# A change to a kernel

A Trainium2 kernel in raw Bass. Each change is traced through the code before it is run; then its result is given, and at the end why.

## The inputs

From the reference program:

~~~python
D_MODEL = 1024
BATCH = 1
SEQ = 1024
DEPTH = 2
N_EVEN = (DEPTH + 1) // 2
N_ODD = DEPTH // 2
LRU_WIDTH = 512
LRU_BLOCKS = 8
LRU_BLOCK = LRU_WIDTH // LRU_BLOCKS
LRU_CONV = 4
LRU_C = 8.0
MLA_HEADS = 8
Q_LORA = 256
KV_LORA = 128
QK_NOPE = 64
QK_ROPE = 32
V_HEAD = 64
ROPE_THETA = 10000.0
Q_BLOCK = 128
EVEN_IN = 2 * LRU_WIDTH + Q_LORA + KV_LORA + QK_ROPE
EVEN_MIX = LRU_WIDTH + MLA_HEADS * V_HEAD
M_HEADS = 4
M_QK = 128
M_V = 256
M_CHUNK = 64
GATE_CAP = 15.0
ODD_IN = 2 * M_HEADS * M_QK + 2 * M_HEADS * M_V + 2 * M_HEADS
ODD_MIX = M_HEADS * M_V
D_FF = 2816
FFN_CONV = 3
EPS = 1e-6
kernel_name = "hybrid_rglru_mla_mlstm_convffn"
~~~

The reference program's inputs, by name, type and shape:

~~~text
x: float32 [1, 1024, 1024]
positions: int32 [1, 1024]
e_norm_g: float32 [1, 1024]
e_w_in: float32 [1, 1024, 1440]
e_lru_conv_w: float32 [1, 4, 512]
e_lru_conv_b: float32 [1, 512]
e_lru_w_a: float32 [1, 8, 64, 64]
e_lru_b_a: float32 [1, 8, 64]
e_lru_w_x: float32 [1, 8, 64, 64]
e_lru_b_x: float32 [1, 8, 64]
e_lru_lambda: float32 [1, 512]
e_q_norm_g: float32 [1, 256]
e_w_qb: float32 [1, 256, 768]
e_kv_norm_g: float32 [1, 128]
e_w_kvb: float32 [1, 128, 1024]
e_w_out: float32 [1, 1024, 1024]
o_norm_g: float32 [1, 1024]
o_w_in: float32 [1, 1024, 3080]
o_b_igate: float32 [1, 4]
o_b_fgate: float32 [1, 4]
o_out_norm_g: float32 [1, 1024]
o_w_out: float32 [1, 1024, 1024]
f_norm_g: float32 [2, 1024]
f_w_up: float32 [2, 1024, 5632]
f_conv_w: float32 [2, 3, 5632]
f_conv_b: float32 [2, 5632]
f_w_down: float32 [2, 2816, 1024]
final_norm_g: float32 [1024]
~~~

## The kernel

This version passes the check below. Parts that the changes do not touch are left out, as marked.

~~~python
from contextlib import ExitStack
import numpy as np
import concourse.bass as bass
from concourse import mybir
ALU = mybir.AluOpType
ACT = mybir.ActivationFunctionType
F32 = mybir.dt.float32
F32R = mybir.dt.float32r
I32 = mybir.dt.int32
AX_X = mybir.AxisListType.X
P = 128
D = 1024
S = 1024
HALF = 512
KT = D // P
TT = S // P
EPS = 1e-6
LRU_W = 512
LRU_T = LRU_W // P
Q_LORA = 256
KV_LORA = 128
HEADS = 8
NOPE, ROPE, VH = 64, 32, 64
QK = NOPE + ROPE
QK_SCALE = float(QK) ** -0.5
MH, MQK, MV = 4, 128, 256
MVA = MV + 2
GATE_CAP = 15.0
D_FF = 2816
FT = D_FF // P
FG = FT // 2
RING = 4
STAGE = 2
# ... lines 34 to 40 left out
TILES = T_FFN1 + 3 * FT
# ... lines 42 to 48 left out
NPAR = _n
C_ID, C_ONE, C_TRI, C_MASKQ, C_MASKS, C_ROPE = 0, P, 2 * P, 3 * P, 4 * P, 5 * P
NCON = 5 * P + 8
TWO_PI = 2.0 * np.pi
# ... lines 53 to 55 left out
MAGIC = 12582912.0
SIN_MAX = 3.1415925
BIG = 1e30
class Chain:
    def __init__(self, eng, sem):
        self.eng, self.sem, self.n, self.shift = eng, sem, 0, 0
    def link(self, ins):
        ins.then_inc(self.sem, 1)
        self.n += 1
        self.eng.wait_ge(self.sem, self.shift + self.n)
    def add(self, ins):
        ins.then_inc(self.sem, 1)
        self.n += 1
        return self.n
    def wait(self, n):
        self.eng.wait_ge(self.sem, self.shift + n)
    def enter(self, i, per):
        self.shift, self.start, self.per = i * per, self.n, per
    def leave(self, count):
        assert self.n - self.start == self.per, (self.n - self.start, self.per)
        self.n += self.per * (count - 1)
        self.shift = 0
def build(nc, wt, xt, pos, par, con, wqb, wkvb, wlru, wg, spill, out, upto=4):
    with ExitStack() as ctx:
        def psum(name, shape):
            return ctx.enter_context(nc.psum_tensor(name, shape, F32))
        sems = {}
        def sem(name):
            if name not in sems:
                sems[name] = ctx.enter_context(nc.semaphore(name))
            return sems[name]
        base = -(-nc.sbuf_base // 32) * 32
        room = (nc.sbuf_usable_end - base) // 32 * 32 - 32
        ctx.enter_context(nc.sbuf_tensor("arena", [P, room // 4], F32))
        KB = 1024
        def at(name, off, shape, dt=F32):
            size = int(np.prod(shape[1:])) * 4
            assert off + size <= room, (name, off, size, room)
            return nc.alloc_sbuf_tensor_at(name, shape, dt, offset=base + off)
# ... lines 95 to 100 left out
        cons = at("cons", c0, [P, NCON])
# ... lines 102 to 127 left out
        qh = at("qh", sh + 16 * KB, [P, 2, S])
        kh = at("kh", sh + 24 * KB, [P, 2, S])
        rt1 = at("rt1", sh + 32 * KB, [P, S])
        rt2 = at("rt2", sh + 36 * KB + 32, [P, S])
        x0 = sh + 41 * KB
        lat = at("lat", x0, [P, 3, S])
        posi = at("posi", x0, [P, S], I32)
        kpe = at("kpe", x0 + 12 * KB, [P, S])
        tab = at("tab", x0 + 16 * KB, [P, S])
# ... lines 137 to 139 left out
        wkvb_s = at("wkvb_s", x0 + 28 * KB, [P, 1024])
        wh = at("wh", x0 + 32 * KB, [P, 2, 3 * P])
        hid_hi = at("hid_hi", sh + 32 * KB, [P, 2, S], F32R)
        hid_lo = at("hid_lo", sh + 40 * KB, [P, 2, S], F32R)
# ... lines 144 to 150 left out
        kT = at("kT", q1 + 16 * KB, [P, MH, S])
        sigo = at("sigo", q1, [P, 2, HALF])
        m1 = q1 + 32 * KB
        cst = at("cst", m1, [P, MH, MVA])
# ... lines 155 to 177 left out
        assert nw + 15 * KB + 512 + MH * MV * 4 <= sh
        ident = cons[:, C_ID:C_ID + P]
        ones = cons[:, C_ONE:C_ONE + P]
        tri = cons[:, C_TRI:C_TRI + P]
        maskq = cons[:, C_MASKQ:C_MASKQ + P]
        masks = cons[:, C_MASKS:C_MASKS + P]
        std, rstd = small[:, 0:8], small[:, 8:16]
        eps = small[:, 16:17]
        lcoef, lexp = small[:, 20:24], small[:, 80:84]
        l0, l1, l2, l3 = small[:, 24:28], small[:, 28:32], small[:, 32:36], small[:, 36:40]
        nmax, rsum, rinv = small[:, 40:42], small[:, 84:88], small[:, 44:46]
        mss, mden, mrd, mt2, msd, mrs, msc = (small[:, 48 + 4 * n:52 + 4 * n] for n in range(7))
        one_col = ones[:, 0:1]
        order = [6, 7, 0, 1, 4, 5, 2, 3]
        turns = [(4, 6, 2), (5, 0, 2), (7, 2, 4)]
        groups_before = [sum(1 if q < 4 else 2 for q in order[:k]) for k in range(TT)]
        group_parity = [g % 2 for g in groups_before]
        def groups_of(qt):
            return [(a, min(4, qt + 1 - a)) for a in range(0, qt + 1, 4)]
        def pcol(name, i, n=1):
            return pars[:, _cols[name] + i:_cols[name] + i + n]
        ps = psum("ps", [P, 8, HALF])
        all_tokens = [slice(s * HALF, (s + 1) * HALF) for s in range(2)]
        w_landed = [sem(f"w_landed{n}") for n in range(STAGE)]
        w_hi, w_ready, w_used = sem("w_hi"), sem("w_ready"), sem("w_used")
        x_in = [sem(f"x_in{k}") for k in range(KT)]
        x_second = [sem(f"x_second{k}") for k in range(KT)]
        half_done = sem("half_done")
        block = ctx.enter_context(nc.Block())
        @block.sync
        def _(sp):
            sp.dma_start(cons[:], con).then_inc(sem("const_in"), 16)
            sp.dma_start(pars[:], par).then_inc(sem("const_in"), 16)
            def load(t, n, round_):
                if n is not None:
                    sp.wait_ge(w_ready, n)
                sp.dma_start(stage[:, round_, :], wt[bass.ds(t * P, P), :]).then_inc(w_landed[round_], 16)
# ... lines 215 to 232 left out
        def _(pool):
            def split(r, landed, hi_count, used):
                slot, st = r % RING, r % STAGE
                pool.wait_ge(w_landed[st], landed)
                if used is not None:
                    pool.wait_ge(w_used, used)
                nc.gpsimd.tensor_tensor(whi[:, slot, :], stage[:, st, :], one_col.to_broadcast([P, 1024]),
                                        ALU.mult).then_inc(w_hi, 1)
                pool.wait_ge(w_hi, hi_count)
                nc.gpsimd.tensor_tensor(wlo[:, slot, :], stage[:, st, :], whi[:, slot, :].bitcast(F32),
                                        ALU.subtract).then_inc(w_ready, 1)
# ... lines 244 to 251 left out
            def rc(n):
                return cons[rows, C_ROPE + n:C_ROPE + n + 1]
# ... lines 254 to 260 left out
            ch.link(nc.gpsimd.tensor_scalar(ang, ang, rc(2), SIN_MAX, ALU.add, ALU.min))
            nc.gpsimd.tensor_scalar(ang, ang, -SIN_MAX, None, ALU.max).then_inc(sem("angles"), 1)
            pool.wait_ge(sem("angles"), 1)
            with pool.Fori(1, TILES // RING) as i:
                for r in range(RING):
# ... lines 266 to 272 left out
        def units(name):
            tiles = small_norms.get(name, KT)
            if name in tile_by_tile:
                return [(k, s) for k in range(tiles) for s in range(2)]
            return [(k, s) for s in range(2) for k in range(tiles)]
        def nbase(name, kind):
            before = norms[:norms.index(name)]
            wide = [n for n in before if n not in small_norms]
            return {"sq": sum(len(units(n)) for n in before), "acc": 2 * (KT - 2) * len(wide),
                    "half": 2 * len(before), "piece": 2 * KT * len(wide)}[kind]
        def sq_count(name, k, s):
            return nbase(name, "sq") + units(name).index((k, s)) + 1
        def acc_count(name, k, s):
            return nbase(name, "acc") + [u for u in units(name) if 1 <= u[0] <= KT - 2].index((k, s)) + 1
        def pe_sums(pe, name, s, squares):
            bank = norm_banks[name][s]
            def add(src, first, last):
                for c in range(4):
                    mm = nc.tensor.matmul(ps[:, bank, c:c + 1], src[:, (4 * s + c) * P:(4 * s + c + 1) * P], one_col,
                                          start=first and c == 0, stop=last, skip_group_check=True)
                return mm
# ... lines 294 to 303 left out
        def pe_spread(pe, name, s, dg):
            pe.wait_ge(sem("norm_diag"), nbase(name, "half") + s + 1)
            nc.tensor.matmul(ps[:, norm_banks[name][s], :], ones, dg[:, all_tokens[s]],
                             start=True, stop=True).then_inc(sem("norm_bc"), 1)
        def act_square(act, name, k, s, src, squares):
            scale = float(small_norms.get(name, KT)) ** -0.5 * float(P) ** -0.5
            if k >= 2:
                act.wait_ge(sem("norm_acc"), acc_count(name, max(1, k - 2), s))
            nc.scalar.activation(squares[:, k % 2, all_tokens[s]], src[:, all_tokens[s]], ACT.Square,
                                 scale=scale).then_inc(sem("norm_sq"), 1)
        def act_std(act, name, s):
            act.wait_ge(sem("norm_mean"), nbase(name, "half") + s + 1)
            nc.scalar.activation(std[:, 4 * s:4 * s + 4], ps[:, norm_banks[name][s], 0:4], ACT.Sqrt,
                                 bias=eps).then_inc(sem("norm_std"), 1)
        def act_squares(act, name, ready, std_at=None):
            for n, (k, s) in enumerate(units(name)):
                ready(k, s)
                act_square(act, name, k, s, hT[:, k, :], sq)
                if n == std_at:
                    act_std(act, name, 0)
        def act_round(act, name, std_0=False):
            if std_0:
                act_std(act, name, 0)
            for n in range(2 * KT):
                if n == 1:
                    act_std(act, name, 1)
                act.wait_ge(sem("norm_xn"), nbase(name, "piece") + n + 1)
                nc.scalar.copy(ahi[:, n % KT, all_tokens[n // KT]], xnf[:, n % 2, 0:HALF]
                               ).then_inc(sem("norm_hi"), 1)
        def dve_accumulate(dve, name, k, s):
            dve.wait_ge(sem("norm_sq"), sq_count(name, k, s))
            if k >= 2:
                dve.wait_ge(sem("norm_acc"), acc_count(name, k - 1, s))
            nc.vector.tensor_tensor(acc[:, all_tokens[s]], (sq[:, 0, :] if k == 1 else acc)[:, all_tokens[s]],
                                    sq[:, k % 2, all_tokens[s]], ALU.add).then_inc(sem("norm_acc"), 1)
        def dve_diagonal(dve, ch, name, s, dg):
            dve.wait_ge(sem("norm_std"), nbase(name, "half") + s + 1)
            ch.link(nc.vector.reciprocal(rstd[:, 4 * s:4 * s + 4], std[:, 4 * s:4 * s + 4]))
            nc.vector.tensor_tensor(dg[:, all_tokens[s]].rearrange("p (c t) -> p c t", c=4),
                                    ident.unsqueeze(1).to_broadcast([P, 4, P]),
                                    rstd[:, 4 * s:4 * s + 4].unsqueeze(2).to_broadcast([P, 4, P]),
                                    ALU.mult).then_inc(sem("norm_diag"), 1)
        def dve_norm(dve, ch, name, gain):
            work = [(n % KT, all_tokens[n // KT]) for n in range(2 * KT)]
            def lo(n):
                k, tok = work[n]
                dve.wait_ge(sem("norm_hi"), nbase(name, "piece") + n + 1)
                nc.vector.tensor_tensor(alo[:, k, tok], xnf[:, n % 2, 0:HALF], ahi[:, k, tok].bitcast(F32),
                                        ALU.subtract).then_inc(sem("norm_ready"), 1)
# ... lines 353 to 364 left out
            lo(len(work) - 1)
        def spread_banks(bank):
            return ps[:, bank:bank + 2, :].rearrange("p a b -> p (a b)")
        def product3(bank, wcols, slot, rhs_k, k_first, k_last, tok):
            hi, lo = whi[:, slot, wcols], wlo[:, slot, wcols]
            nc.tensor.matmul(bank, hi, rhs_k[0][:, tok], start=k_first, stop=False)
            nc.tensor.matmul(bank, hi, rhs_k[1][:, tok], start=False, stop=False)
            return nc.tensor.matmul(bank, lo, rhs_k[0][:, tok], start=False, stop=k_last)
        def m_tile(pe, t, slot, banks, evac=None, xn=None):
            pe.wait_ge(w_ready, t + 1)
            for s in range(2):
                if evac is not None:
                    evac(s)
                for k in range(KT):
                    if xn is not None:
                        xn(k, s)
                    mm = product3(ps[:, banks[s], :], slice(k * P, (k + 1) * P), slot,
                                  (ahi[:, k, :], alo[:, k, :]), k == 0, k == KT - 1,
                                  slice(s * HALF, (s + 1) * HALF))
                mm.then_inc(half_done if s == 0 else w_used, 1)
        def normed_tiles(pe, t, name, count=2):
            pe.wait_ge(w_ready, t + count)
            for s in range(2):
                for k in range(KT):
                    if s == 0 and k == 4:
                        pe_spread(pe, name, 1, diag)
                    pe.wait_ge(sem("norm_ready"), nbase(name, "piece") + s * KT + k + 1)
                    for n in range(count):
                        mm = product3(ps[:, 2 * n + s, :], slice(k * P, (k + 1) * P), (t + n) % RING,
                                      (ahi[:, k, :], alo[:, k, :]), k == 0, k == KT - 1, all_tokens[s])
                        if k == KT - 1:
                            mm.then_inc(half_done if s == 0 else w_used, 1)
        def pe_mlp(pe, L, t0, next_norm):
            up_read, added = sem(L + "up_read"), sem(L + "added")
            def up(t, slot, n, gv):
                m_tile(pe, t, slot, (2 * gv, 2 * gv + 1),
                       lambda s: pe.wait_ge(up_read, n * 4 + 2 * gv + s - 3))
# ... lines 402 to 421 left out
            def pair(t, tm, g, last=False):
                for gv in range(2):
                    up(t + gv, (tm + gv) % RING, g * 2 + 1, gv)
                if not last:
                    for gv in range(2):
                        up(t + 2 + gv, (tm + 2 + gv) % RING, g * 2 + 2, gv)
                d = 2 if last else 4
                down(t + d, ((tm + d) % RING, (tm + d + 1) % RING), g, last)
# ... lines 430 to 436 left out
        def half_base(t):
            n = t
            for a, b in ((T_L1_V, T_L1_V + 8),):
                n -= max(0, min(t, b) - a)
            for f in (T_FFN0, T_FFN1):
                if t >= f + 3 * FT:
                    n -= FT
            return n
        def act_mlp(act, ch, L, t0):
            hb = half_base(t0)
            def evac(n, t, gv, first=False):
                buf = upg if gv == 0 else upv
                if not first:
                    act.wait_ge(sem(L + "conv"), n * 2 + gv - 1)
                for s in range(2):
                    if s == 0:
                        act.wait_ge(half_done, n * 2 + (hb + gv + 1))
                    else:
                        act.wait_ge(w_used, t + gv + 1)
                    nc.scalar.copy(buf[:, 2 + s * HALF:2 + (s + 1) * HALF],
                                   ps[:, 2 * gv + s, :]).then_inc(sem(L + "up_read"), 1)
            def finish(n, j, down=None):
                act.wait_ge(sem(L + "conv"), n * 2 + 2)
                nc.scalar.activation(cvg[:, :], cvg[:, :], ACT.Silu).then_inc(sem(L + "silu"), 1)
                act.wait_ge(sem(L + "prod"), n + 1)
                if down is not None:
                    act.wait_ge(w_used, down)
                nc.scalar.copy(hid_hi[:, j, :], cvv[:, :]).then_inc(sem(L + "hid_hi"), 1)
            def pair(t, g, last=False):
                for gv in range(2):
# ... lines 467 to 491 left out
                def w(i):
                    return pars[:, bass.ds(n * 8 + (col + gv * 4 + i), 1)]
# ... lines 494 to 503 left out
            def conv(n, gv):
                for i in range(3):
                    conv_step(n, gv, i)
            def prod(n):
                dve.wait_ge(sem(L + "silu"), n + 1)
                nc.vector.tensor_tensor(cvv[:, :], cvg[:, :], cvv[:, :], ALU.mult).then_inc(sem(L + "prod"), 1)
            def lo(n, j):
                dve.wait_ge(sem(L + "hid_hi"), n + 1)
                nc.vector.tensor_tensor(hid_lo[:, j, :], cvv[:, :], hid_hi[:, j, :].bitcast(F32),
                                        ALU.subtract).then_inc(sem(L + "hid"), 1)
                dve.wait_ge(sem(L + "hid"), n + 1)
# ... lines 515 to 573 left out
        def m_tiles(pe, t0, count, read, ready):
            with pe.Fori(0, count // 4) as i:
                for b in range(4):
                    m_tile(pe, i * 4 + (t0 + b), (t0 + b) % RING, (2 * (b % 2), 2 * (b % 2) + 1),
                           lambda s: pe.wait_ge(read, i * 8 + (2 * b + s + 1)),
                           ready if b == 0 else None)
# ... lines 580 to 594 left out
        def _(pe):
# ... lines 596 to 603 left out
            with pe.Fori(0, LRU_T // 2) as i:
                for jj in range(2):
# ... lines 606 to 614 left out
                    for g in range(2):
                        for s in range(2):
                            nc.tensor.matmul(ps[:, 4 + 2 * g + s, :], wlfix[:, jj, g * P:(g + 1) * P],
                                             xc[:, s * HALF:(s + 1) * HALF], start=True, stop=True
                                             ).then_inc(sem("lru_pre"), 1)
            t = 2 * LRU_T
# ... lines 621 to 632 left out
            for s in range(2):
                pe_sums(pe, "nq", s, sqb)
            for s in range(2):
                pe_spread(pe, "nq", s, diagb)
            pe.wait_ge(sem("wb_in"), 32)
            pe.wait_ge(sem("kv_normed"), 1)
            wv = wkvb_s[:, :].rearrange("p (h e) -> p h e", h=HEADS)[:, :, NOPE:NOPE + VH]
            for c in range(TT):
                if c >= 2:
                    pe.wait_ge(sem("v_read"), c - 1)
                nc.tensor.matmul(ps[:, 2 + c % 2, :], lat[:, 2, c * P:(c + 1) * P], wv,
                                 start=True, stop=True).then_inc(sem("v_mm"), 1)
            def project(h, par, part):
                if part == 0:
                    pe.wait_ge(sem("wh_in"), h * 3 + 3)
                pe.wait_ge(sem("proj_read"), h * 4 + part)
                s = part % 2
                tok = slice(s * HALF, (s + 1) * HALF)
                if part < 2:
                    for k in range(2):
                        mm = nc.tensor.matmul(ps[:, 0, :], wh[:, par, k * P:(k + 1) * P], lat[:, k, tok],
                                              start=(k == 0), stop=(k == 1))
                else:
                    mm = nc.tensor.matmul(ps[0:NOPE, 0, :], wh[:, par, 2 * P:2 * P + NOPE], lat[:, 2, tok],
                                          start=True, stop=True)
                mm.then_inc(sem("proj"), 1)
            def scores(h, par, k, step):
                qt = order[k]
                if k == 0:
                    pe.wait_ge(sem("proj_read"), h * 4 + 4)
                if not isinstance(step, int) or step >= 2:
                    pe.wait_ge(sem("probs"), (step - 1) + 1)
                b = 1 + 2 * (k % 2)
                n = (qt + 1) * P
                for a in range(0, n, HALF):
                    w = min(HALF, n - a)
                    mm = nc.tensor.matmul(ps[:, b + a // HALF, 0:w], qh[0:QK, par, qt * P:(qt + 1) * P],
                                          kh[0:QK, par, a:a + w], start=True, stop=True)
                mm.then_inc(sem("scores"), 1)
            def transpose(k, step, grp):
                pe.wait_ge(sem("probs"), step + 1 + 1)
                for n, (a, w) in enumerate(groups_of(order[k])):
                    pe.wait_ge(sem("pt_read"), grp + n + 1)
                    for kb in range(a, a + w):
                        mm = nc.tensor.transpose(ps[:, 5 + (group_parity[k] + n) % 2, (kb - a) * P:(kb - a + 1) * P],
                                                 pbuf[:, k % 2, kb * P:(kb + 1) * P], ident)
                    mm.then_inc(sem("pt"), 1)
            def weigh(h, k, step, grp):
                pe.wait_ge(sem("o_read"), step + 1)
                qt = order[k]
                o = ps[:, 7, 0:VH]
                for n, (a, w) in enumerate(groups_of(qt)):
                    pe.wait_ge(sem("pt_read"), (grp + (n + 2)) + 1)
                    for kb in range(a, a + w):
                        mm = nc.tensor.matmul(o, ptb[:, k % 2, kb * P:(kb + 1) * P],
                                              vtok[:, kb, bass.ds(h * VH, VH)], start=(kb == 0), stop=(kb == qt),
                                              skip_group_check=True)
                mm.then_inc(sem("o"), 1)
            def turn(p, n, last):
                _, first, blocks = turns[n]
                done = max(order.index(b) for b in range(first, first + blocks))
                pe.wait_ge(sem("o_read"), (p * 16 + (8 + done + 1)) + 1)
                if n == 0:
                    pe.wait_ge(sem("proj_read"), p * 8 + (8 if last else 12))
                else:
                    pe.wait_ge(sem("y_read"), p * 3 + n + 1)
                for b in range(blocks):
                    mm = nc.tensor.transpose(ps[:, 0, b * P:(b + 1) * P], opair[:, first + b, :], ident)
                mm.then_inc(sem("yt"), 1)
            def head_pair(p, last=False):
                for i in range(16):
                    par, k = i // 8, i % 8
                    step = p * 16 + i
                    grp = p * 24 + (12 * par + groups_before[k])
                    transpose(k, step, grp)
                    j = i + 2
                    if not (last and j >= 16):
                        scores(p * 2 + j // 8, (j // 8) % 2, j % 8, p * 16 + j)
                    if i == 0:
                        pe.wait_ge(sem("y_read"), p * 3 + 1)
                    if k < 4 and not (last and par == 1):
                        project(p * 2 + par + 1, 1 - par, k)
                    weigh(p * 2 + par, k, step, grp)
                    for n, (slot, _, _) in enumerate(turns):
                        if par == 1 and slot == k:
                            turn(p, n, last)
            pe.wait_ge(sem("v_read"), TT)
            pe.wait_ge(sem("q_normed"), 2)
            pe.wait_ge(sem("kpe_ready"), 1)
            for part in range(4):
                project(0, 0, part)
            for i in range(2):
                scores(0, 0, i, i)
            with pe.Fori(0, HEADS // 2 - 1) as p:
                head_pair(p)
            head_pair(HEADS // 2 - 1, last=True)
            pe.wait_ge(sem("lru_split"), LRU_T)
            pe.wait_ge(sem("y_read"), len(turns) * (HEADS // 2) + 1)
            m_tiles(pe, T_L0_OUT, KT, sem("L0res"), None)
            for s in range(2):
                pe_sums(pe, "F0n", s, sq)
            pe_spread(pe, "F0n", 0, diag)
            pe_mlp(pe, "F0", T_FFN0, "n1")
            def gate_product():
                pe.wait_ge(sem("wg_split"), 1)
                for s in range(2):
                    for k in range(KT):
                        wk, tok = slice(k * P, (k + 1) * P), slice(s * HALF, (s + 1) * HALF)
                        nc.tensor.matmul(ps[:, 4 + s, :], wghi[:, wk], ahi[:, k, tok], start=(k == 0), stop=False)
                        nc.tensor.matmul(ps[:, 4 + s, :], wghi[:, wk], alo[:, k, tok], start=False, stop=False)
                        mm = nc.tensor.matmul(ps[:, 4 + s, :], wglo[:, wk], ahi[:, k, tok], start=False,
                                              stop=(k == KT - 1))
                    mm.then_inc(sem("g_mm"), 1)
            def gates_turn():
                pe.wait_ge(sem("g_in"), 1)
                for c in range(TT):
                    mm = nc.tensor.transpose(ps[:, 6, c * 8:(c + 1) * 8], grow[:, c * P:(c + 1) * P], ident[0:8, 0:8])
                mm.then_inc(sem("g_pre"), 1)
            def gates_sum():
                pe.wait_ge(sem("g_sp"), 1)
                nc.tensor.matmul(ps[:, 5, 0:TT * MH], tri, gsp, start=True, stop=True
                                 ).then_inc(sem("g_cum"), 1)
            def gates_rows():
                pe.wait_ge(sem("g_a"), 2)
                nc.tensor.transpose(ps[0:32, 6, 0:P], ga, ident)
                nc.tensor.transpose(ps[0:32, 6, P:2 * P], gnb, ident).then_inc(sem("g_turned"), 1)
            def gates_ends():
                pe.wait_ge(sem("g_max"), 2)
                nc.tensor.matmul(ps[0:1, 7, 0:32], gAT[0:32, P - 1:P], ident[0:32, 0:32], start=True, stop=True)
                nc.tensor.matmul(ps[0:1, 7, 32:64], g_last, ident[0:32, 0:32], start=True, stop=True
                                 ).then_inc(sem("g_rows"), 1)
            def gates_spread():
                pe.wait_ge(sem("g_m"), 1)
                nc.tensor.matmul(ps[0:32, 7, 64:65], m_row, ones[0:1, 0:1], start=True, stop=True)
                nc.tensor.matmul(ps[:, 7, 128:160], ones[0:1, :], m_row, start=True, stop=True)
                nc.tensor.matmul(ps[:, 7, 160:192], ones[0:1, :], ml_row, start=True, stop=True
                                 ).then_inc(sem("g_spread"), 1)
            def gates_stabilisers():
                pe.wait_ge(sem("g_MT"), 1)
                nc.tensor.transpose(ps[:, 7, 256:288], gMT[0:32, :], ident[0:32, 0:32]).then_inc(sem("g_M"), 1)
# ... lines 773 to 846 left out
            def chunk_turn(c):
                for b in range(2):
                    n = 2 * c + b
                    pe.wait_ge(sem("m_hn"), c + 1)
                    if n >= 1:
                        pe.wait_ge(sem("m_y"), 4 * n)
                    for i in range(4):
                        h, e = 2 * b + i // 2, i % 2
                        mm = nc.tensor.transpose(ps[:, 7, i * P:(i + 1) * P], mhn[:, h, e * P:(e + 1) * P], ident)
                    mm.then_inc(sem("m_turned"), 1)
# ... lines 857 to 875 left out
        def _(act):
# ... lines 877 to 880 left out
            act.dma_start(wlru_s[:], wlru).then_inc(sem("wlru_in"), 16)
            act.dma_start(wkvb_s[:], wkvb).then_inc(sem("wb_in"), 16)
            act.wait_ge(sem("const_in"), 32)
            act.wait_ge(sem("eps_set"), 1)
            act.wait_ge(sem("lam_abs"), 1)
            nc.scalar.activation(l1, l0, ACT.Exp).then_inc(sem("lam_exp"), 1)
            act_squares(act, "n0", lambda k, s: act.wait_ge((x_in, x_second)[s][k], 16), KT + 1)
            act_round(act, "n0")
            def lru_par(j, n):
                return pars[:, bass.ds(j * 8 + (_cols["lru"] + n), 1)]
            act.wait_ge(sem("wlru_in"), 16)
            act.wait_ge(sem("lcoef"), 1)
            act.wait_ge(sem("angles"), 1)
            nc.scalar.activation(tab[64:128, :], lat[64:128, 1, :], ACT.Sin,
                                 scale=cons[64:128, C_ROPE + 3:C_ROPE + 4]).then_inc(sem("tab_ready"), 1)
            with act.Fori(0, LRU_T // 2) as i:
                for jj in range(2):
                    j = i * 2 + jj
                    t = i * 4 + 2 * jj
                    act.wait_ge(sem("lru_pre"), j * 4 + 1)
                    nc.scalar.copy(wlfix[:, jj, :], wlru_s[:, bass.ds(j, 1), :].rearrange("p a b -> p (a b)")
                                   ).then_inc(sem("wlfix_in"), 1)
                    act.wait_ge(sem("xc_ready"), j + 1)
                    act.wait_ge(half_done, t + 1)
                    nc.scalar.copy(xrp[:, 3:3 + HALF], ps[:, 0, :]).then_inc(sem("xr_read"), 1)
                    act.wait_ge(w_used, t + 1)
                    nc.scalar.copy(xrp[:, 3 + HALF:3 + S], ps[:, 1, :]).then_inc(sem("xr_read"), 1)
                    act.wait_ge(sem("ylru"), j + 1)
                    act.wait_ge(w_used, t + 2)
# ... lines 910 to 915 left out
                                         bias=lru_par(j, 6)).then_inc(sem("lru_i"), 1)
                    act.wait_ge(sem("lru_r"), j + 1 + 1)
                    nc.scalar.activation(lc[:, :], lr[:, :], ACT.Exp,
                                         scale=small[:, bass.ds(j + 80, 1)]).then_inc(sem("lru_a"), 1)
                    act.wait_ge(sem("lru_a"), j + 1)
                    nc.scalar.activation(lr[:, :], lr[:, :], ACT.Tanh,
                                         scale=small[:, bass.ds(j + 20, 1)]).then_inc(sem("lru_u"), 1)
                    act.wait_ge(sem("lru_u"), j + 1)
                    nc.scalar.activation(ls[:, :], lr[:, :], ACT.Sqrt).then_inc(sem("lru_sq"), 1)
            t = 2 * LRU_T
            act.wait_ge(sem("lru_pre"), 4 * LRU_T + 1)
            act.dma_start(wqb_s[:], wqb).then_inc(sem("wb_in"), 16)
            act.wait_ge(sem("tab_ready"), 1)
            def latent(n, t, banks):
                act.wait_ge(w_used, t + 1)
                nc.scalar.copy(lat[:, n, :], spread_banks(banks)).then_inc(sem("lat_in"), 1)
            latent(2, t, 0)
            act.wait_ge(sem("lat_in"), 1)
            for s in range(2):
                act_square(act, "nk", 0, s, lat[:, 2, :], sqb)
            latent(0, t + 1, 2)
            for s in range(2):
                act_std(act, "nk", s)
            latent(1, t + 2, 4)
            for k in range(2):
                act.wait_ge(sem("lat_in"), k + 2)
                for s in range(2):
                    act_square(act, "nq", k, s, lat[:, k, :], sqb)
            for s in range(2):
                act_std(act, "nq", s)
            act.wait_ge(w_used, T_L0_OUT)
            for j in range(LRU_T):
                act.wait_ge(sem("ylru"), j + 1 + 1)
                nc.scalar.copy(ahi[:, j, :], ylru[:, j, :]).then_inc(sem("lru_hi"), 1)
            for c in range(TT):
                act.wait_ge(sem("v_mm"), c + 1)
                nc.scalar.copy(vtok[:, c, :], ps[:, 2 + c % 2, :]).then_inc(sem("v_read"), 1)
            act.wait_ge(sem("wb_in"), 32)
            def head_weights(h, par):
                if not isinstance(h, int) or h >= 2:
                    act.wait_ge(sem("proj"), h * 4 - 4)
                for n in range(2):
                    nc.scalar.copy(wh[:, par, n * P:(n + 1) * P],
                                   wqb_s[:, n, bass.ds(h * P, P)]).then_inc(sem("wh_in"), 1)
                nc.scalar.copy(wh[:, par, 2 * P:3 * P], wkvb_s[:, bass.ds(h * P, P)]).then_inc(sem("wh_in"), 1)
            def nope(h, par, part):
                s = part % 2
                tok = slice(s * HALF, (s + 1) * HALF)
                act.wait_ge(sem("proj"), h * 4 + (part + 1))
                if part < 2:
                    nc.scalar.mul(qh[0:NOPE, par, tok], ps[0:NOPE, 0, :], QK_SCALE).then_inc(sem("q_nope"), 1)
                else:
                    nc.scalar.copy(kh[0:NOPE, par, tok], ps[0:NOPE, 0, :]).then_inc(sem("proj_read"), 1)
            def exps(k, step):
                n = (order[k] + 1) * P
                act.wait_ge(sem("nmax"), step + 1)
                b = 1 + 2 * (k % 2)
                sc = ps[:, b:b + 2, :].rearrange("p a b -> p (a b)")[:, 0:n]
                nc.scalar.activation(pbuf[:, k % 2, 0:n], sc, ACT.Exp, bias=nmax[:, k % 2:k % 2 + 1],
                                     accum_out=rsum[:, k % 4:k % 4 + 1]).then_inc(sem("probs"), 1)
            def turned(k, step, grp):
                act.wait_ge(sem("o"), step + 1)
                for n, (a, w) in enumerate(groups_of(order[k])):
                    act.wait_ge(sem("pt"), grp + (n + 1))
                    nc.scalar.copy(ptb[:, k % 2, a * P:(a + w) * P],
                                   ps[:, 5 + (group_parity[k] + n) % 2, 0:w * P]).then_inc(sem("pt_read"), 1)
            def y_hi(p, n):
                _, first, blocks = turns[n]
                act.wait_ge(sem("yt"), (p * 3 + (n + 1)) + 1)
                nc.scalar.copy(ahi[:, bass.ds(p + LRU_T, 1), first * P:(first + blocks) * P].rearrange("p a b -> p (a b)"),
                               ps[:, 0, 0:blocks * P]).then_inc(sem("y_hi"), 1)
            def head_pair(p, last=False):
                for i in range(16):
                    par, k = i // 8, i % 8
                    if not (last and i == 15):
                        exps((i + 1) % 8, p * 16 + (i + 1))
                    turned(k, p * 16 + i, p * 24 + (12 * par + groups_before[k]))
                    for n, (slot, _, _) in enumerate(turns):
                        if par == 1 and k == min(slot + 1, 7):
                            y_hi(p, n)
                    if k < 4 and not (last and par == 1):
                        nope(p * 2 + par + 1, 1 - par, k)
                    if k == 4 and not last:
                        head_weights(p * 2 + par + 2, par)
            act.wait_ge(sem("kpe_in"), 2)
            act.wait_ge(sem("ylru"), LRU_T + 1)
            head_weights(0, 0)
            head_weights(1, 1)
            for part in range(4):
                nope(0, 0, part)
            exps(0, 0)
            with act.Fori(0, HEADS // 2 - 1) as p:
                head_pair(p)
            head_pair(HEADS // 2 - 1, last=True)
            act.wait_ge(sem("o"), 8 * HEADS + 2)
            for k in range(KT):
                act.dma_start(hT[:, k, :], xt[k * P:(k + 1) * P, :]).then_inc(x_in[k], 16)
            act_squares(act, "F0n", lambda k, s: act.wait_ge(sem("L0res"), 2 * k + s + 5))
            act_round(act, "F0n", std_0=True)
            act_mlp(act, ch, "F0", T_FFN0)
            last_added = 2 * KT * (FG - 1) + 4
            act_squares(act, "n1", lambda k, s: act.wait_ge(sem("F0added"), last_added + KT * s + k + 1), KT + 5)
# ... lines 1018 to 1020 left out
            act.wait_ge(sem("wg_in"), 16)
            nc.scalar.copy(wghi[:], wgs[:]).then_inc(sem("wg_hi"), 1)
            hb = half_base(T_L1)
            def head_part(h, qk):
                for s in range(2):
                    if s == 0:
                        act.wait_ge(half_done, hb + 2 * h + qk + 1)
                    else:
                        act.wait_ge(w_used, T_L1 + 2 * h + qk + 1)
                    tok = slice(s * HALF, (s + 1) * HALF)
                    if qk == 0:
                        ins = nc.scalar.mul(qT[:, h, tok], ps[:, s, :], float(MQK) ** -0.5)
                    else:
                        ins = nc.scalar.copy(kT[:, h, tok], ps[:, 2 + s, :])
                    ins.then_inc(sem("l1_read"), 1)
            head_part(0, 0)
            head_part(0, 1)
            act.wait_ge(sem("g_mm"), 2)
            nc.scalar.copy(grow, spread_banks(4)[0:8, :]).then_inc(sem("g_in"), 1)
            head_part(1, 0)
            tv = gt.rearrange("p (c g) -> p c g", c=TT)
            act.wait_ge(sem("g_z"), 1)
            nc.scalar.activation(gt, gz, ACT.Tanh, scale=1.0 / GATE_CAP).then_inc(sem("g_tanh"), 1)
            act.wait_ge(sem("g_tanh"), 1)
            ch.link(nc.scalar.activation(gex.rearrange("p (c g) -> p c g", c=TT), tv[:, :, MH:2 * MH], ACT.Exp,
                                         scale=-GATE_CAP))
            nc.scalar.activation(gsp, gex, ACT.Ln, bias=one_col).then_inc(sem("g_sp"), 1)
            head_part(1, 1)
# ... lines 1049 to 1062 left out
            def stab(c):
                act.wait_ge(sem("m_bc"), c + 1)
                if c >= 2:
                    act.wait_ge(sem("msw"), c - 1)
                for h in range(MH):
                    nc.scalar.activation(mw[:, c % 2, h * P:(h + 1) * P], ps[:, 0, h * P:(h + 1) * P], ACT.Exp,
                                         bias=ga[:, 4 * c + h:4 * c + h + 1], scale=-1.0).then_inc(sem("mw"), 1)
            def squares(c, h):
                act.wait_ge(sem("m_num_read"), 4 * c + h + 1)
                if c + h >= 1:
                    act.wait_ge(sem("m_sq"), 4 * c + h)
                nc.scalar.activation(junk[:], mnum[:, h, 0:MV], ACT.Square,
                                     accum_out=mss[:, h:h + 1]).then_inc(sem("m_sq"), 1)
            act.wait_ge(sem("g_e"), 1)
            stab(0)
            for c in range(TT):
# ... lines 1079 to 1090 left out
                act.wait_ge(sem("m_v"), c + 1)
                nc.scalar.activation(msd, mt2, ACT.Sqrt, bias=eps, scale=1.0 / MV).then_inc(sem("m_sd"), 1)
            hb = half_base(T_L1_O)
            for m in range(KT):
# ... lines 1095 to 1118 left out
        def _(dve):
            ch = Chain(dve, sem("dve_chain"))
# ... lines 1121 to 1155 left out
                    def w(n):
                        return pars[:, bass.ds(j * 8 + (_cols["lru"] + n), 1)]
# ... lines 1158 to 1180 left out
            dve.wait_ge(sem("norm_bc"), nbase("nk", "half") + 2)
            nc.vector.scalar_tensor_tensor(out=lat[:, 2, :], in0=lat[:, 2, :], scalar=pcol("kv_g", 0),
                                           in1=spread_banks(0), op0=ALU.mult, op1=ALU.mult
                                           ).then_inc(sem("kv_normed"), 1)
            dve.wait_ge(w_used, T_L0_OUT)
            dve.wait_ge(sem("tab_ready"), 1)
            a32, b32 = slice(NOPE, QK), slice(QK, P)
            kr = spread_banks(6)
            nc.vector.tensor_tensor(rt1[a32, :], kr[a32, :], tab[a32, :], ALU.mult)
            ch.link(nc.vector.tensor_tensor(rt2[a32, :], kr[b32, :], tab[b32, :], ALU.mult))
            nc.vector.tensor_tensor(kpe[a32, :], rt1[a32, :], rt2[a32, :], ALU.add).then_inc(sem("kpe_ready"), 1)
            for s in range(2):
                dve_diagonal(dve, ch, "nq", s, diagb)
            dve.wait_ge(sem("norm_bc"), nbase("nq", "half") + 2)
            for k in range(2):
                nc.vector.scalar_tensor_tensor(out=lat[:, k, :], in0=lat[:, k, :], scalar=pcol("q_g", k),
                                               in1=spread_banks(4), op0=ALU.mult, op1=ALU.mult
                                               ).then_inc(sem("q_normed"), 1)
            for j in range(LRU_T):
                dve.wait_ge(sem("lru_hi"), j + 1)
                nc.vector.tensor_tensor(alo[:, j, :], ylru[:, j, :], ahi[:, j, :].bitcast(F32),
                                        ALU.subtract).then_inc(sem("lru_split"), 1)
            dve.wait_ge(sem("kpe_ready"), 1)
            dve.wait_ge(sem("lru_split"), LRU_T)
            for par in range(2):
                nc.vector.tensor_copy(kh[a32, par, :], kpe[a32, :]).then_inc(sem("kpe_in"), 1)
            def rotate(h, par, part, per_chain):
                tok = slice(part * HALF, (part + 1) * HALF)
                dve.wait_ge(sem("q_nope"), h * 2 + (part + 1))
                nc.vector.scalar_tensor_tensor(out=rt1[a32, 0:HALF], in0=ps[a32, 0, :], scalar=QK_SCALE,
                                               in1=tab[a32, tok], op0=ALU.mult, op1=ALU.mult)
                ch.link(nc.vector.scalar_tensor_tensor(out=rt2[a32, 0:HALF], in0=ps[b32, 0, :], scalar=QK_SCALE,
                                                       in1=tab[b32, tok], op0=ALU.mult, op1=ALU.mult))
                nc.vector.tensor_tensor(qh[a32, par, tok], rt1[a32, 0:HALF], rt2[a32, 0:HALF], ALU.add
                                        ).then_inc(sem("proj_read"), 1)
            def maxima(k, step):
                n = (order[k] + 1) * P
                b = 1 + 2 * (k % 2)
                sc = ps[:, b:b + 2, :].rearrange("p a b -> p (a b)")
                dve.wait_ge(sem("scores"), step + 1)
                if not isinstance(step, int) or step >= 1:
                    dve.wait_ge(sem("probs"), (step - 1) + 1)
                ch.link(nc.vector.tensor_tensor(sc[:, n - P:n], sc[:, n - P:n], maskq, ALU.add))
                nc.vector.tensor_reduce(nmax[:, k % 2:k % 2 + 1], sc[:, 0:n], AX_X, ALU.max,
                                        negate=True).then_inc(sem("nmax"), 1)
            def outputs(p, par, k, step):
                dve.wait_ge(sem("probs"), step + 1 + 1)
                ch.link(nc.vector.reciprocal(rinv[:, k % 2:k % 2 + 1], rsum[:, k % 4:k % 4 + 1]))
                dve.wait_ge(sem("o"), step + 3)
                if par == 0:
                    dve.wait_ge(sem("yt"), p * 3 + 1)
                nc.vector.tensor_scalar(opair[:, order[k], par * VH:(par + 1) * VH],
                                        ps[:, 7, 0:VH],
                                        rinv[:, k % 2:k % 2 + 1], None, ALU.mult).then_inc(sem("o_read"), 1)
            def y_lo(p, n):
                _, first, blocks = turns[n]
                tok = slice(first * P, (first + blocks) * P)
                dve.wait_ge(sem("y_hi"), p * 3 + (n + 1))
                hi = ahi[:, bass.ds(p + LRU_T, 1), tok].rearrange("p a b -> p (a b)")
                lo = alo[:, bass.ds(p + LRU_T, 1), tok].rearrange("p a b -> p (a b)")
                nc.vector.tensor_tensor(lo, ps[:, 0, 0:blocks * P], hi.bitcast(F32), ALU.subtract
                                        ).then_inc(sem("y_read"), 1)
            def head_pair(p, last=False):
                for i in range(16):
                    par, k = i // 8, i % 8
                    if not (last and i >= 14):
                        maxima((i + 2) % 8, p * 16 + (i + 2))
                    if k < 2 and not (last and par == 1):
                        rotate(p * 2 + par + 1, 1 - par, k, None)
                    outputs(p, par, k, p * 16 + i)
                    for n, (slot, _, _) in enumerate(turns):
                        if par == 1 and k == min(slot + 1, 7):
                            y_lo(p, n)
            for part in range(2):
                rotate(0, 0, part, None)
            for i in range(2):
                maxima(i, i)
            with dve.Fori(0, HEADS // 2 - 1) as p:
                ch.enter(p, 36)
                head_pair(p)
            ch.leave(HEADS // 2 - 1)
            head_pair(HEADS // 2 - 1, last=True)
            dve_out(dve, ch, "L0", T_L0_OUT, 32, "F0n")
            dve_norm(dve, ch, "F0n", "f_g0")
            dve_mlp(dve, ch, "F0", T_FFN0, 0, "n1")
            dve.sem_inc(sem("sigo"), 4)
            dve.sem_inc(sem("L1res"), 4)
# ... lines 1268 to 1306 left out
            def stab_rows(c):
                if c == 0:
                    dve.wait_ge(sem("g_MT"), 1)
                else:
                    dve.wait_ge(sem("m_bc"), c)
                for h in range(MH):
                    ins = nc.vector.tensor_scalar(mtx[0:32, h * P:(h + 1) * P], gMT[0:32, :],
                                                  ident[0:32, 4 * c + h:4 * c + h + 1], None, ALU.mult)
                ins.then_inc(sem("mtx"), 1)
            def weights(c):
                dve.wait_ge(sem("mw"), 4 * c + 4)
                dve.wait_ge(sem("m_qk"), c + 1)
                if c >= 2:
                    dve.wait_ge(sem("m_kv"), 4 * c - 4)
                nc.vector.tensor_tensor(msw[:, c % 2, :], ps[:, 1, :], mw[:, c % 2, :], ALU.mult
                                        ).then_inc(sem("msw"), 1)
                dve.wait_ge(sem("m_kt"), c + 1)
                for h in range(MH):
                    n = 4 * c + h
                    nc.vector.tensor_scalar(mkw[:, c % 2, h * P:(h + 1) * P], ps[:, 2, h * P:(h + 1) * P],
                                            g_exp[:, 64 + n:65 + n], None, ALU.mult).then_inc(sem("mkw"), 1)
            def gather(c):
                for b in range(2):
                    dve.wait_ge(sem("m_turned"), 2 * c + b + 1)
                    for i in range(4):
                        h, e = 2 * b + i // 2, i % 2
                        nc.vector.tensor_scalar(vaug[:, c, h, e * P:(e + 1) * P], ps[:, 7, i * P:(i + 1) * P],
                                                pcol("out_g", 2 * h + e), None, ALU.mult).then_inc(sem("m_y"), 1)
# ... lines 1335 to 1399 left out
def _m_tile(w, cols):
    k = w.shape[0] // P
    return w[:, cols].reshape(k, P, P).transpose(1, 0, 2).reshape(P, k * P)
def _mlp_tiles(up, down):
    def ups(f):
        return [_m_tile(up, slice(f * P, (f + 1) * P)), _m_tile(up, slice(D_FF + f * P, D_FF + (f + 1) * P))]
    tiles = ups(0)
    for g in range(FG):
        tiles += ups(2 * g + 1)
        if g < FG - 1:
            tiles += ups(2 * g + 2)
        tiles += [down[(2 * g + j) * P:(2 * g + j + 1) * P, :] for j in range(2)]
    return tiles
def kernel(**inputs):
# ... lines 1414 to 1456 left out
    def columns(v):
        return v.reshape(-1, P).T
    par = np.zeros((P, NPAR), np.float32)
    def put(name, v):
        par[:, _cols[name]:_cols[name] + v.shape[1]] = v
# ... lines 1462 to 1472 left out
    put("gate_b", np.broadcast_to(np.tile(np.concatenate([a["o_b_igate"][0], a["o_b_fgate"][0]]), TT), (P, 8 * TT)))
# ... lines 1474 to 1485 left out
    con[NOPE:, C_ROPE] = np.tile(freq, 4)
# ... lines 1487 to 1495 left out
    aps = {n: nc.dram_tensor("in_" + n, v.shape, mybir.dt.from_np(v.dtype), kind="ExternalInput").ap()
           for n, v in arrays.items()}
    spill = nc.dram_tensor("spill", (P, KT * S), F32, kind="Internal").ap()
    out = nc.dram_tensor("out_0", (D, S), F32, kind="ExternalOutput").ap()
# ... lines 1500 to 1503 left out
~~~

## The check

Each version is built for the chip and then run in the instruction-level simulator with its race detector on. The run must end, and the outputs must be finite and agree with the reference within bounds. A version can fail by a data race, a semaphore race, a deadlock, NaN or inf, wrong values, a read of memory that it has not written, or a refusal by the build. The simulator fills memory that was never written with NaN and refuses most reads of bytes that still belong to an earlier tile.

## Change 1, to the kernel above

~~~diff
--- before.py
+++ after.py
@@ -192,6 +192,7 @@
         turns = [(4, 6, 2), (5, 0, 2), (7, 2, 4)]
         groups_before = [sum(1 if q < 4 else 2 for q in order[:k]) for k in range(TT)]
         group_parity = [g % 2 for g in groups_before]
+        first_banks = (0, 5, 6, 7)
         def groups_of(qt):
             return [(a, min(4, qt + 1 - a)) for a in range(0, qt + 1, 4)]
         def pcol(name, i, n=1):
@@ -642,18 +643,19 @@
                     pe.wait_ge(sem("v_read"), c - 1)
                 nc.tensor.matmul(ps[:, 2 + c % 2, :], lat[:, 2, c * P:(c + 1) * P], wv,
                                  start=True, stop=True).then_inc(sem("v_mm"), 1)
-            def project(h, par, part):
+            def project(h, par, part, bank=0):
                 if part == 0:
                     pe.wait_ge(sem("wh_in"), h * 3 + 3)
-                pe.wait_ge(sem("proj_read"), h * 4 + part)
+                if bank == 0 and not (isinstance(h, int) and h == 0):
+                    pe.wait_ge(sem("proj_read"), h * 4 + part)
                 s = part % 2
                 tok = slice(s * HALF, (s + 1) * HALF)
                 if part < 2:
                     for k in range(2):
-                        mm = nc.tensor.matmul(ps[:, 0, :], wh[:, par, k * P:(k + 1) * P], lat[:, k, tok],
+                        mm = nc.tensor.matmul(ps[:, bank, :], wh[:, par, k * P:(k + 1) * P], lat[:, k, tok],
                                               start=(k == 0), stop=(k == 1))
                 else:
-                    mm = nc.tensor.matmul(ps[0:NOPE, 0, :], wh[:, par, 2 * P:2 * P + NOPE], lat[:, 2, tok],
+                    mm = nc.tensor.matmul(ps[0:NOPE, bank, :], wh[:, par, 2 * P:2 * P + NOPE], lat[:, 2, tok],
                                           start=True, stop=True)
                 mm.then_inc(sem("proj"), 1)
             def scores(h, par, k, step):
@@ -720,7 +722,7 @@
             pe.wait_ge(sem("q_normed"), 2)
             pe.wait_ge(sem("kpe_ready"), 1)
             for part in range(4):
-                project(0, 0, part)
+                project(0, 0, part, first_banks[part])
             for i in range(2):
                 scores(0, 0, i, i)
             with pe.Fori(0, HEADS // 2 - 1) as p:
@@ -890,9 +892,6 @@
                 return pars[:, bass.ds(j * 8 + (_cols["lru"] + n), 1)]
             act.wait_ge(sem("wlru_in"), 16)
             act.wait_ge(sem("lcoef"), 1)
-            act.wait_ge(sem("angles"), 1)
-            nc.scalar.activation(tab[64:128, :], lat[64:128, 1, :], ACT.Sin,
-                                 scale=cons[64:128, C_ROPE + 3:C_ROPE + 4]).then_inc(sem("tab_ready"), 1)
             with act.Fori(0, LRU_T // 2) as i:
                 for jj in range(2):
                     j = i * 2 + jj
@@ -925,6 +924,9 @@
             t = 2 * LRU_T
             act.wait_ge(sem("lru_pre"), 4 * LRU_T + 1)
             act.dma_start(wqb_s[:], wqb).then_inc(sem("wb_in"), 16)
+            act.wait_ge(sem("angles"), 1)
+            nc.scalar.activation(tab[64:128, :], lat[64:128, 1, :], ACT.Sin,
+                                 scale=cons[64:128, C_ROPE + 3:C_ROPE + 4]).then_inc(sem("tab_ready"), 1)
             act.wait_ge(sem("tab_ready"), 1)
             def latent(n, t, banks):
                 act.wait_ge(w_used, t + 1)
@@ -958,14 +960,14 @@
                     nc.scalar.copy(wh[:, par, n * P:(n + 1) * P],
                                    wqb_s[:, n, bass.ds(h * P, P)]).then_inc(sem("wh_in"), 1)
                 nc.scalar.copy(wh[:, par, 2 * P:3 * P], wkvb_s[:, bass.ds(h * P, P)]).then_inc(sem("wh_in"), 1)
-            def nope(h, par, part):
+            def nope(h, par, part, bank=0):
                 s = part % 2
                 tok = slice(s * HALF, (s + 1) * HALF)
                 act.wait_ge(sem("proj"), h * 4 + (part + 1))
                 if part < 2:
-                    nc.scalar.mul(qh[0:NOPE, par, tok], ps[0:NOPE, 0, :], QK_SCALE).then_inc(sem("q_nope"), 1)
+                    nc.scalar.mul(qh[0:NOPE, par, tok], ps[0:NOPE, bank, :], QK_SCALE).then_inc(sem("q_nope"), 1)
                 else:
-                    nc.scalar.copy(kh[0:NOPE, par, tok], ps[0:NOPE, 0, :]).then_inc(sem("proj_read"), 1)
+                    nc.scalar.copy(kh[0:NOPE, par, tok], ps[0:NOPE, bank, :]).then_inc(sem("proj_read"), 1)
             def exps(k, step):
                 n = (order[k] + 1) * P
                 act.wait_ge(sem("nmax"), step + 1)
@@ -1002,7 +1004,7 @@
             head_weights(0, 0)
             head_weights(1, 1)
             for part in range(4):
-                nope(0, 0, part)
+                nope(0, 0, part, first_banks[part])
             exps(0, 0)
             with act.Fori(0, HEADS // 2 - 1) as p:
                 head_pair(p)
@@ -1204,14 +1206,14 @@
             dve.wait_ge(sem("lru_split"), LRU_T)
             for par in range(2):
                 nc.vector.tensor_copy(kh[a32, par, :], kpe[a32, :]).then_inc(sem("kpe_in"), 1)
-            def rotate(h, par, part, per_chain):
+            def rotate(h, par, part, bank=0):
                 tok = slice(part * HALF, (part + 1) * HALF)
                 dve.wait_ge(sem("q_nope"), h * 2 + (part + 1))
-                nc.vector.scalar_tensor_tensor(out=rt1[a32, 0:HALF], in0=ps[a32, 0, :], scalar=QK_SCALE,
+                nc.vector.scalar_tensor_tensor(out=rt1[a32, tok], in0=ps[a32, bank, :], scalar=QK_SCALE,
                                                in1=tab[a32, tok], op0=ALU.mult, op1=ALU.mult)
-                ch.link(nc.vector.scalar_tensor_tensor(out=rt2[a32, 0:HALF], in0=ps[b32, 0, :], scalar=QK_SCALE,
+                ch.link(nc.vector.scalar_tensor_tensor(out=rt2[a32, tok], in0=ps[b32, bank, :], scalar=QK_SCALE,
                                                        in1=tab[b32, tok], op0=ALU.mult, op1=ALU.mult))
-                nc.vector.tensor_tensor(qh[a32, par, tok], rt1[a32, 0:HALF], rt2[a32, 0:HALF], ALU.add
+                nc.vector.tensor_tensor(qh[a32, par, tok], rt1[a32, tok], rt2[a32, tok], ALU.add
                                         ).then_inc(sem("proj_read"), 1)
             def maxima(k, step):
                 n = (order[k] + 1) * P
@@ -1246,13 +1248,13 @@
                     if not (last and i >= 14):
                         maxima((i + 2) % 8, p * 16 + (i + 2))
                     if k < 2 and not (last and par == 1):
-                        rotate(p * 2 + par + 1, 1 - par, k, None)
+                        rotate(p * 2 + par + 1, 1 - par, k)
                     outputs(p, par, k, p * 16 + i)
                     for n, (slot, _, _) in enumerate(turns):
                         if par == 1 and k == min(slot + 1, 7):
                             y_lo(p, n)
             for part in range(2):
-                rotate(0, 0, part, None)
+                rotate(0, 0, part, first_banks[part])
             for i in range(2):
                 maxima(i, i)
             with dve.Fori(0, HEADS // 2 - 1) as p:
~~~

### Trace

1. The hunks in order.
 - `first_banks = (0, 5, 6, 7)` is added as a Python tuple.
 - PE `project` takes `bank=0` and writes `ps[:, bank, :]`. Its `proj_read` wait stays only for bank 0 with h not the integer 0.
 - The PE prologue passes banks 0, 5, 6, 7 for parts 0..3.
 - ACT loses the `angles` wait and the Sin into `tab[64:128]` before the LRU loop. Both reappear after the loop, after the `wqb_s` DMA is issued and before the `tab_ready` wait.
 - ACT `nope` takes `bank` and reads it; its prologue passes the tuple.
 - DVE `rotate` swaps `per_chain` for `bank` and uses `rt1`/`rt2` at `tok` instead of `0:HALF`. Both callers are changed.

2. Who held banks 0, 5, 6 and 7 before the prologue projections?
 - Bank 0: the nk spread, read by the DVE op that increments `kv_normed`. PE runs `pe.wait_ge(sem("kv_normed"), 1)` before the v products.
 - Bank 5: the upper half of `spread_banks(4)`, read by both q_g ops. `pe.wait_ge(sem("q_normed"), 2)` covers both, and through `norm_bc` also the earlier Sqrt reads.
 - Banks 6 and 7: `kr = spread_banks(6)`, read by the rt1 product and then the rt2 product. rt2 is chain-linked, and only then does the add increment `kpe_ready`. The Trainium skill's PSUM page calls the VectorE queue strict FIFO, so rt1's read precedes rt2's. PE waits for `kpe_ready` 1.
 - The v products use `2 + c % 2`, banks 2 and 3, and PE waits `v_read` 8.
 All four banks are free when `project(0, 0, 0, 0)` issues.

3. The prologue without `proj_read` waits.
 Part 0 writes bank 0, proj=1. Part 1 writes bank 5, proj=2. Part 2 writes `ps[0:64, 6]`, proj=3. Part 3 writes `ps[0:64, 7]`, proj=4. No bank is written twice, so nothing here needs a reader to finish. ACT `nope` part n waits for proj n+1, which comes only from the nth in-order product; part 1's increment sits on its k=1 matmul. Each product starts with `start=True`, and the skill's zero region covers only that bank, so no open group is cleared.

4. Can two engines meet in one bank?
 Bank 0: PE finishes, ACT reads after proj 1, DVE reads after `q_nope` 1, which the ACT read itself carries. Bank 5 is the same with 2 and 2. Banks 6 and 7 are read by ACT alone after proj 3 and 4. PE may write bank 6 while ACT reads 5 and DVE reads 0, but those are different banks. No conflict.

5. `proj_read` now has unordered increments: DVE adds one each for rotate parts 0 and 1, ACT one each for nope parts 2 and 3. Can a wait be met by the wrong ones?
 The first waiter is `scores(0, 0, 0, 0)`, `pe.wait_ge(sem("proj_read"), h * 4 + 4)` = 4. Exactly four increments exist until head 1 is projected, and that follows on PE. So 4 means all of them, in any order. The waits for 1, 2 and 3 are the ones skipped. `project(1, 1, 0)` asks for 4, part 1 asks for 5, and those are again serial through bank 0. In the loop h is `p * 2 + par + 1`, at least 1, so waits remain; for p=3 (an int) and par=0, h=7 and the waits stay too.

6. Later users of banks 5, 6, 7.
 `transpose(0, ...)` at k=0 has group_parity 0, so qt=6 uses banks 5 then 6. It follows the 4-wait of step 5 on PE, so DVE's read of bank 5 and ACT's read of 6 are done. `weigh` in bank 7 and the opening scores in banks 1..4 come after it likewise. The scores banks were last used by nk (1), v (2, 3) and nq (4), all waited for in step 2.

7. Progress: PE issues all four products on `wh_in` 3 and the step 2 waits. ACT's nope 0..3 need only proj; ACT reaches `exps(0, 0)` and waits nmax 1. DVE rotates need `q_nope` 1 and 2, then maxima needs scores 1, which needs `proj_read` 4. There is no cycle.

8. `rotate` at `tok`. Part 0 uses columns 0..511, part 1 uses 512..1023. `rt1` is `[P, S]`, at sh+32 KiB to sh+36 KiB; `rt2` is sh+36 KiB+32 to sh+40 KiB+32; x0 is sh+41 KiB. Within bounds. `kh` ends at sh+32 KiB. Both halves were already written whole by the kpe computation, whose add is waited for by `dve.wait_ge(sem("kpe_ready"), 1)`. `hid_hi` overlays the area, but only in the MLP after the heads. The operand shapes are 32 x 512 throughout, and `tab[.., tok]`, the ps read, rt1 and `qh[.., tok]` agree. Each `scalar_tensor_tensor` has one PSUM input as before. The rt2 link precedes the add; rt1 is ahead of rt2 in the strict queue. Rotate links once, so a pair gives 16 maxima + 4 rotates + 16 outputs = 36, matching `ch.enter(p, 36)`. No caller still passes `None` as bank.

9. The Sin move. It reads `lat[64:128, 1, :]`, x0+4 to x0+8 KiB, and writes tab, x0+16 to x0+20 KiB. Does someone overwrite the angles during the LRU loop? On ACT, `lat` is first written by `latent(2, ...)`, after the moved Sin; row 1 is written by `latent(1, ...)`, after `tab_ready` 1. The nearby printed `kpe` at x0+12 and `wkvb_s` at x0+28 do not cover row 1. `wqb_s`, whose DMA is now in flight beside the Sin, and the LRU scratch have their addresses in left-out lines, which are not guessed at. `tab` and `wqb_s` are both live during the heads, so those two cannot overlap in the passing kernel.

10. Does an earlier consumer need `tab_ready`? The printed waiters are ACT itself, right after, and DVE before the kr products, after `w_used` T_L0_OUT. Both come after the LRU loop, and the Sin depends only on `angles`, which Pool raises before its own loop. Some LRU lines on DVE and PE are left out. Scale and partitions are unchanged, so the value is the same. The table switch for Sin only moves; the ScalarE page says a compiler pass inserts the loads.

11. Removing the early `angles` wait on ACT: the printed LRU ops there write `wlfix`, `xrp`, `lr`, `lc` and `ls`, none of them printed as Pool's angle storage. Nothing printed relied on that order.

12. Weighing. The PSUM spread is fully ordered; its riskiest access is part 1 into bank 5 without a wait, closed by `q_normed` 2 before it and by `proj_read` 4 before the first scores and transposes. The remaining doubt is the longer life of the angles across the LRU loop, whose scratch addresses are not printed. The forecast is a pass.

Verdict before the run: it passes the check (chance of passing: 86 in 100).

### Result

The version passed the check.

## Why change 1 passed

A near version failed with a data race:

~~~text
RaceCondition: Single-core race (core 0)
WRITE(rt1_78) without proper synchronization with prior op READ(rt1_78) which is DVE instruction #134, but this WRITE is only synchronized with DVE instructions through #133.
Prior Instruction I-8109 : DVE TensorTensor wait:S[dve_chain]>=60 out=[dt.float32@qh_76_set+131072:[[2048, 32], [1, 512]]] in=[dt.float32@rt1_78_set+65536:[[1024, 32], [1, 512]], dt.float32@rt2_79_set+65536:[[1024, 32], [1, 512]]] op=AluOpType.add  update:S[proj_read]++1
[cut]
~~~

From that version to this one:

~~~diff
--- before.py
+++ after.py
@@ -1210,9 +1210,9 @@
                 tok = slice(part * HALF, (part + 1) * HALF)
                 dve.wait_ge(sem("q_nope"), h * 2 + (part + 1))
-                nc.vector.scalar_tensor_tensor(out=rt1[a32, 0:HALF], in0=ps[a32, bank, :], scalar=QK_SCALE,
+                nc.vector.scalar_tensor_tensor(out=rt1[a32, tok], in0=ps[a32, bank, :], scalar=QK_SCALE,
                                                in1=tab[a32, tok], op0=ALU.mult, op1=ALU.mult)
-                ch.link(nc.vector.scalar_tensor_tensor(out=rt2[a32, 0:HALF], in0=ps[b32, bank, :], scalar=QK_SCALE,
+                ch.link(nc.vector.scalar_tensor_tensor(out=rt2[a32, tok], in0=ps[b32, bank, :], scalar=QK_SCALE,
                                                        in1=tab[b32, tok], op0=ALU.mult, op1=ALU.mult))
-                nc.vector.tensor_tensor(qh[a32, par, tok], rt1[a32, 0:HALF], rt2[a32, 0:HALF], ALU.add
+                nc.vector.tensor_tensor(qh[a32, par, tok], rt1[a32, tok], rt2[a32, tok], ALU.add
                                         ).then_inc(sem("proj_read"), 1)
             def maxima(k, step):
~~~

The place that could most easily have broken is the DVE scratch reuse between `rotate(0, 0, 0, ...)` and `rotate(0, 0, 1, ...)`. Before the change, `project(0, 0, 1)` waited for `proj_read` 1, raised by part 0's add. Its result led through `proj` and `q_nope` to part 1, so that add had finished reading `rt1` before part 1 wrote it. The change drops this wait for head 0, and banks 0 and 5 need none. Then `q_nope` 2 says nothing about the add.

The near version used `rt1[a32, 0:HALF]` for both parts. Its message names the earlier read: the TensorTensor add with `dve_chain>=60`, reading `rt1_78_set+65536` and raising `proj_read`. The write is synchronised only through #133, likely part 0's linked `rt2` product; the write itself is likely part 1's `rt1` product.

Here `tok` gives part 0 columns 0..511 and part 1 columns 512..1023, so they share no bytes. A later head returns to the first half only after `project(1, 1, 0)` has waited for `proj_read` 4; part 1 of that head waits for 5.

The deciding rule comes from the message: a later DVE write over bytes that an earlier DVE op reads needs a wait covering that read or an explicit drain. The near version's effect on a chip is not run.

The trace in hindsight. The forecast was right. The counts hold: four `proj_read` increments before the first scores, and 16 + 4 + 16 = 36 chain links. Steps 2 to 6 close the PSUM and semaphore risks. The deciding scratch risk was not closed: step 8 gives the disjoint columns, "part 0 uses columns 0..511, part 1 uses 512..1023", but only as bounds and shapes. It never asks whether part 0's add may still be reading when part 1 writes. Step 3 considers the dropped wait only for banks, and step 12 names bank 5 as the riskiest. Steps 9 to 11 rest partly on left-out addresses and lines; the pass settles those doubts for the simulator.

To carry over. When a cross-engine wait is removed because each product now has its own PSUM bank, check which SBUF scratch reuse on the reading engine that wait also ordered, and whether successive uses now touch separate bytes.
